# A change to a kernel

A Trainium2 kernel in Tile. Each change is traced through the code before it is run; then its result is given, and at the end why.

## The inputs

From the reference program:

~~~python
D_MODEL = 2048
BATCH = 1
SEQ = 512
DEPTH = 1
DN_HEADS = D_MODEL // 256
DN_HEAD_DIM = 128
DN_DIM = DN_HEADS * DN_HEAD_DIM
CONV_WIDTH = 4
CHUNK = 64
DF_HEADS = D_MODEL // 512
DF_HEAD_DIM = 128
DF_DIM = DF_HEADS * 2 * DF_HEAD_DIM
Q_BLOCK = 128
NUM_BUCKETS = 32
MAX_DISTANCE = 128
D_FF = 4 * D_MODEL
IN_COLS = 4 * DN_DIM + 2 * DN_HEADS + 3 * DF_DIM
MIX_WIDTH = DN_DIM + DF_DIM
kernel_name = "hybrid_gdn_diffattn_block"
_drawn_inputs = setup_inputs
def setup_inputs(seed: int = 0) -> dict:
    key = jax.random.key(seed)
    ks = jax.random.split(key, 20)
    f32 = jnp.float32
    nrm = lambda k, shape, s: jax.random.normal(k, shape, f32) * s
    x = jax.random.normal(ks[0], (BATCH, SEQ, D_MODEL), f32)
    attn_norm = 1.0 + nrm(ks[1], (DEPTH, D_MODEL), 0.02)
    w_in = nrm(ks[2], (DEPTH, D_MODEL, IN_COLS), D_MODEL ** -0.5)
    conv_w = nrm(ks[3], (DEPTH, CONV_WIDTH, 3 * DN_DIM), CONV_WIDTH ** -0.5)
    a_log = jnp.log(jax.random.uniform(ks[4], (DEPTH, DN_HEADS), f32, 1.0, 16.0))
    dt = jnp.exp(jax.random.uniform(ks[5], (DEPTH, DN_HEADS), f32, math.log(1e-3), math.log(1e-1)))
    dt_bias = dt + jnp.log(-jnp.expm1(-dt))
    dn_norm = 1.0 + nrm(ks[6], (DEPTH, DN_HEAD_DIM), 0.02)
    lambda_q1 = nrm(ks[7], (DEPTH, DF_HEAD_DIM), 0.1)
    lambda_k1 = nrm(ks[8], (DEPTH, DF_HEAD_DIM), 0.1)
    lambda_q2 = nrm(ks[9], (DEPTH, DF_HEAD_DIM), 0.1)
    lambda_k2 = nrm(ks[10], (DEPTH, DF_HEAD_DIM), 0.1)
    df_norm = 1.0 + nrm(ks[11], (DEPTH, 2 * DF_HEAD_DIM), 0.02)
    rel_bias = nrm(ks[12], (NUM_BUCKETS, DF_HEADS), 0.2)
    w_o = nrm(ks[13], (DEPTH, MIX_WIDTH, D_MODEL), MIX_WIDTH ** -0.5)
    mlp_norm = 1.0 + nrm(ks[14], (DEPTH, D_MODEL), 0.02)
    w_up = nrm(ks[15], (DEPTH, D_MODEL, D_FF), D_MODEL ** -0.5)
    w_down = nrm(ks[16], (DEPTH, D_FF, D_MODEL), D_FF ** -0.5)
    final_norm = 1.0 + nrm(ks[17], (D_MODEL,), 0.02)
    return {"x": x, "attn_norm": attn_norm, "w_in": w_in, "conv_w": conv_w,
            "a_log": a_log, "dt_bias": dt_bias, "dn_norm": dn_norm,
            "lambda_q1": lambda_q1, "lambda_k1": lambda_k1,
            "lambda_q2": lambda_q2, "lambda_k2": lambda_k2, "df_norm": df_norm,
            "rel_bias": rel_bias, "w_o": w_o, "mlp_norm": mlp_norm,
            "w_up": w_up, "w_down": w_down, "final_norm": final_norm}
def setup_inputs(seed=0):
    import zlib
    import numpy as np
    out = dict(_drawn_inputs(seed))
    spreads = {}
    factors = {'dn_norm': 7.644,
     'lambda_k1': 3.53,
     'lambda_q2': 3.444,
     'df_norm': 5.601,
     'mlp_norm': 3.393,
     'final_norm': 2.819}
    for name, (base, spread) in spreads.items():
        noise = np.random.default_rng([zlib.crc32(name.encode()), seed]).standard_normal(out[name].shape)
        drawn = base * np.exp(spread * noise) if base else spread * noise
        out[name] = __import__('jax').numpy.asarray(drawn.astype(out[name].dtype))
    for name, factor in factors.items():
        out[name] = (out[name] * factor).astype(out[name].dtype)
    return out
~~~

## The kernel

This version passes the check below. Parts that the changes do not touch are left out, as marked.

~~~python
import math
from contextlib import ExitStack, nullcontext
import numpy as np
import concourse.bass as bass
import concourse.tile as tile
from concourse import mybir
from concourse._compat import with_exitstack
from concourse.masks import make_identity
F32 = mybir.dt.float32
F32R = mybir.dt.float32r
AF = mybir.ActivationFunctionType
ALU = mybir.AluOpType
AX = mybir.AxisListType.X
P = 128
S = 512
NT = S // P
D = 2048
KD = D // P
NH = 8
NF = 4
DFF = 8192
NB = 32
NEG = -1.0e30
@with_exitstack
def hybrid_block(ctx: ExitStack, tc: tile.TileContext, x, attn_norm, w_in, conv_w, a_log, dt_bias,
                 dn_norm, lq1, lk1, lq2, lk2, df_norm, rel_bias, w_o, mlp_norm, w_up, w_down,
                 final_norm, onehot, out):
    nc = tc.nc
    V, A, G, T = nc.vector, nc.scalar, nc.gpsimd, nc.tensor
    cp = ctx.enter_context(tc.tile_pool(name="cp", bufs=1))
    mp = ctx.enter_context(tc.tile_pool(name="mp", bufs=1))
    bp = ctx.enter_context(tc.tile_pool(name="bp", bufs=1))
    dp = ctx.enter_context(tc.tile_pool(name="dp", bufs=1, space=bass.MemoryType.DRAM))
    ps = ctx.enter_context(tc.tile_pool(name="ps", bufs=8, space=bass.MemoryType.PSUM))
    BUFS = {"g": 21, "u": 16, "raw": 7, "hi": 3, "lo": 3}
    uid = [0]
    def big(tag, shape, dt=F32, nm=None):
        uid[0] += 1
        return bp.tile(shape, dt, tag=tag, bufs=BUFS[tag], name=f"{nm or tag}_{uid[0]}")
    def small(n, nm="sm", dt=F32):
        uid[0] += 1
        return mp.tile([P, n], dt, tag=f"small{n}", bufs=8, name=f"{nm}_{uid[0]}")
    def bank():
        uid[0] += 1
        return ps.tile([P, 512], F32, tag="p", bufs=8, name=f"p_{uid[0]}")
    acc = sps = bank
    def flat(t):
        return t.rearrange("p c s -> p (c s)")
    def quad(t):
        return t.rearrange("p (c s) -> p c s", c=NT)
    xt = []
    for t in range(NT):
        row = []
        for i in range(2):
            z = big("g", [P, 2, 512], nm="x")
            (nc.sync if i else A).dma_start(out=flat(z), in_=x[0, t * P:(t + 1) * P, i * 1024:(i + 1) * 1024])
            row += [z[:, 0, :], z[:, 1, :]]
        xt.append(row)
    ident = cp.tile([P, P], F32, name="ident")
    make_identity(nc, ident)
    ones = cp.tile([P, P], F32, name="ones")
    G.memset(ones, 1.0)
    upper = cp.tile([P, P], F32, name="upper")
    G.affine_select(upper, ones, [[1, P]], ALU.is_ge, 0.0, base=0, channel_multiplier=-1)
    slow = cp.tile([P, P], F32, name="slow")
    G.affine_select(slow, ones, [[-1, P]], ALU.is_gt, 0.0, base=0, channel_multiplier=1)
    flip = cp.tile([P, P], F32, name="flip")
    G.affine_select(flip, ones, [[1, P]], ALU.is_equal, 0.0, base=-(P - 1), channel_multiplier=1)
    mhalf = cp.tile([P, 16], F32, name="mhalf")
    G.memset(mhalf, -0.5)
    vrow = cp.tile([39, P], F32, name="vrow")
# ... lines 72 to 74 left out
    crow = cp.tile([96, P], F32, name="crow")
# ... lines 76 to 78 left out
    vec = cp.tile([P, 39], F32, name="vec")
# ... lines 80 to 82 left out
    cw = cp.tile([P, 96], F32, name="cw")
    V.tensor_scalar(cw, pc[:, 0:96], 0.5, None, op0=ALU.mult)
    g_attn, g_mlp, g_dn = vec[:, 0:16], vec[:, 16:32], vec[:, 32:33]
    g_df = cp.tile([P, 2], F32, name="g_df")
    lam_init = 0.8 - 0.6 * math.exp(-0.3 * 0)
    V.tensor_scalar(g_df, vec[:, 33:35], 1.0 - lam_init, None, op0=ALU.mult)
    alb = cp.tile([P, 16], F32, name="alb")
    A.dma_start(out=alb[:, 0:8], in_=bass.AP(a_log.tensor, a_log.offset, [[0, P], [1, 8]]))
    A.dma_start(out=alb[:, 8:16], in_=bass.AP(dt_bias.tensor, dt_bias.offset, [[0, P], [1, 8]]))
    ea = cp.tile([P, 8], F32, name="ea")
    A.activation(ea, alb[:, 0:8], AF.Exp)
    lp = cp.tile([P, 2], F32, name="lp")
    V.tensor_mul(lp[:, 0:1], vec[:, 35:36], vec[:, 36:37])
    V.tensor_mul(lp[:, 1:2], vec[:, 37:38], vec[:, 38:39])
    plam = sps()
    T.matmul(plam[:, 0:2], lhsT=ones, rhs=lp, start=True, stop=True)
    le = cp.tile([P, 2], F32, name="le")
    A.activation(le, plam[:, 0:2], AF.Exp)
    lam = cp.tile([P, 1], F32, name="lam")
    V.scalar_tensor_tensor(lam, le[:, 0:1], lam_init, le[:, 1:2], op0=ALU.add, op1=ALU.subtract)
    rb = cp.tile([P, NF], F32, name="rb")
    G.memset(rb, 0.0)
    G.memset(rb[32:33, :], NEG)
    A.dma_start(out=rb[0:NB, :], in_=rel_bias)
    oh = big("g", [P, 383], nm="oh")
    A.dma_start(out=oh, in_=onehot)
    prb = sps()
    T.matmul(prb[:NF, :383], lhsT=rb, rhs=oh, start=True, stop=True)
    rrow = big("g", [NF, 383], nm="rrow")
    V.tensor_copy(rrow, prb[:NF, :383])
    rscr = dp.tile([NF, 383], F32, name="rscr")
    A.dma_start(out=rscr, in_=rrow)
    def rsqrt(dst, src, n, scale, eps):
        t = small(n, "rs")
        G.tensor_scalar(t, src, scale, eps, op0=ALU.mult, op1=ALU.add)
        G.tensor_tensor(dst, t, mhalf[:, 0:n], op=ALU.pow)
    def load_w(src, shape, chain=True):
        raw = big("raw", [P, int(np.prod(shape[1:]))])
        with tc.issue_after(last_load[0].ins) if last_load[0] else nullcontext():
            d = nc.sync.dma_start(out=raw.rearrange("p (k n) -> p k n", k=shape[1]), in_=src)
        if chain:
            last_load[0] = d
        return raw
    last_load = [None]
    def parts(raw, k, tags=("hi", "lo")):
        n = raw.shape[1]
        hi, lo = (big(t, [P, n], F32R) for t in tags)
        A.activation(hi, raw, AF.Copy)
        V.tensor_sub(lo, raw, hi.bitcast(F32))
        return tuple(z.rearrange("p (k n) -> p k n", k=k) for z in (hi, lo))
    def split(src, shape, tags=("hi", "lo")):
        return parts(load_w(src, shape), shape[1], tags)
    def split_rows(psrc, scale):
        u = big("u", [P, 2, 512], F32R)
        hi, lo = u[:, 0, :], u[:, 1, :]
        if scale is None:
            A.activation(hi, psrc, AF.Copy)
            V.tensor_sub(lo, psrc, hi.bitcast(F32))
        else:
            A.activation(hi, psrc, AF.Identity, scale=scale)
            V.scalar_tensor_tensor(lo, psrc, scale, hi.bitcast(F32), op0=ALU.mult, op1=ALU.subtract)
        return hi, lo
    def to_feature_major(rows, rstd, scales):
        r = []
        for q in range(4):
            rq = []
            for t in range(NT):
                if t % 2 == 0:
                    z = big("g", [P, 2, 512], nm="un")
                V.tensor_scalar(z[:, t % 2, :], rows[t][q], rstd[t], None, op0=ALU.mult)
                rq.append(z[:, t % 2, :])
            for k in range(4 * q, 4 * q + 4):
                pt = bank()
                for t in range(NT):
                    T.transpose(pt[:, t * P:(t + 1) * P], rq[t][:, (k % 4) * P:(k % 4 + 1) * P], ident)
                r.append(split_rows(pt, scales[:, k:k + 1]))
        return r
    def sumsq(src, col, on_act):
        junk = big("g", [P, 512], nm="junk")
        if on_act:
            A.activation(junk, src, AF.Square, accum_out=col)
        else:
            V.scalar_tensor_tensor(junk, src, 1.0, src, op0=ALU.mult, op1=ALU.mult, accum_out=col)
    def rms_col(ss, eps):
        tot = small(1, "tot")
        V.tensor_reduce(tot, ss, axis=AX, op=ALU.add)
        rs = small(1, "rstd")
        rsqrt(rs, tot, 1, 1.0 / D, eps)
        return rs
    def rms_rows(rows, eps, on_act=(True, True, True, True)):
        r = []
        for t in range(NT):
            ss = small(4, "ss")
            for q in range(4):
                sumsq(rows[t][q], ss[:, q:q + 1], on_act[q])
            r.append(rms_col(ss, eps))
        return r
    def cols_steps(po, w, col, act):
        for u in range(2):
            hi, lo = split(w[u * 1024:(u + 1) * 1024, col:col + P].rearrange("(k p) n -> p k n", p=P), [P, 8, P])
            for j in range(8):
                k = u * 8 + j
                ah, al = act[k]
                T.matmul(po, lhsT=hi[:, j, :], rhs=ah, start=k == 0, stop=False)
                T.matmul(po, lhsT=hi[:, j, :], rhs=al, start=False, stop=False)
                T.matmul(po, lhsT=lo[:, j, :], rhs=ah, start=False, stop=k == KD - 1)
            yield
    def gemm_cols(w, col, act):
        po = acc()
        for _ in cols_steps(po, w, col, act):
            pass
        return po
    def gemm_rows(w, row0, nk, col, n, act):
        po = [acc() for _ in range(NT)]
        per = max(j for j in range(1, 1024 // n + 1) if nk % j == 0)
        for u in range(nk // per):
            r0 = row0 + u * per * P
            hi, lo = split(w[r0:r0 + per * P, col:col + n].rearrange("(k p) n -> p k n", p=P), [P, per, n])
            for j in range(per):
                k = u * per + j
                ah, al = act[k]
                for t in range(NT):
                    o = po[t][:, 0:n]
                    st = slice(t * P, (t + 1) * P)
                    T.matmul(o, lhsT=ah[:, st], rhs=hi[:, j, :], start=k == 0, stop=False)
                    T.matmul(o, lhsT=ah[:, st], rhs=lo[:, j, :], start=False, stop=False)
                    T.matmul(o, lhsT=al[:, st], rhs=hi[:, j, :], start=False, stop=k == nk - 1)
        return po
    uT = to_feature_major(xt, rms_rows(xt, 1e-6, (True, False, True, False)), g_attn)
    W = w_in[0]
    C_Z, C_DQ, C_DK, C_DV = 3072, 4112, 5136, 6160
    sz = [big("g", [P, 2, NT, P], nm="sz") for _ in range(4)]
    ab = cp.tile([P, NT, 16], F32, name="ab")
    for lo_h, nh in ((0, 3), (3, 3), (6, 2)):
        n = nh * P + (16 if lo_h == 6 else 0)
        po = gemm_rows(W, 0, KD, C_Z + lo_h * P, n, uT)
        for t in range(NT):
            th = big("g", [P, nh * P], nm="th")
            A.activation(th, po[t][:, 0:nh * P], AF.Tanh, scale=0.5)
            for i in range(nh):
                hd = lo_h + i
                V.scalar_tensor_tensor(sz[hd // 2][:, hd % 2, t, :], th[:, i * P:(i + 1) * P], 1.0,
                                       po[t][:, i * P:(i + 1) * P], op0=ALU.add, op1=ALU.mult)
            if lo_h == 6:
                V.tensor_copy(ab[:, t, :], po[t][:, nh * P:nh * P + 16])
    NS = NH * NT
    beta = cp.tile([P, NH, NT], F32, name="beta")
    gg = cp.tile([P, NH, NT], F32, name="gg")
    bv = ab[:, :, 0:8].rearrange("p t h -> p h t")
    av = ab[:, :, 8:16].rearrange("p t h -> p h t")
    def s32(nm):
        uid[0] += 1
        return mp.tile([P, NH, NT], F32, tag="s32", bufs=6, name=f"{nm}_{uid[0]}")
# ... lines 236 to 251 left out
    for c in (13, 11, 9, 7, 5, 3, 1):
        V.tensor_mul(dd, dd, s2)
        V.tensor_scalar(dd, dd, 1.0 / c, None, op0=ALU.add)
    V.scalar_tensor_tensor(dd, ex, 2.0, dd, op0=ALU.mult, op1=ALU.mult)
    V.tensor_scalar(xa, xa, 0.0, None, op0=ALU.max)
    V.tensor_add(dd, dd, xa)
    V.scalar_tensor_tensor(gg, dd, -1.0, ea.unsqueeze(2).to_broadcast([P, NH, NT]), op0=ALU.mult, op1=ALU.mult)
    ggf = gg.rearrange("p h t -> p (h t)")
    dec = cp.tile([P, 3, NH, NT], F32, name="dec")
    for i, m in enumerate((upper, slow, ones)):
        pg = sps()
        T.matmul(pg[:, 0:NS], lhsT=m, rhs=ggf, start=True, stop=True)
        A.activation(dec[:, i].rearrange("p h t -> p (h t)"), pg[:, 0:NS], AF.Exp)
    def conv_silu(po, tile_i, dst):
        z = big("g", [P, 2, 512], nm="cv")
        c, th = z[:, 0, :], z[:, 1, :]
        A.activation(c, po, AF.Identity, scale=cw[:, 72 + tile_i:73 + tile_i])
        for sft in (1, 2, 3):
            j = 3 - sft
            V.scalar_tensor_tensor(c[:, sft:], po[:, 0:512 - sft], cw[:, 24 * j + tile_i:24 * j + tile_i + 1],
                                   c[:, sft:], op0=ALU.mult, op1=ALU.add)
        A.activation(th, c, AF.Tanh)
        V.scalar_tensor_tensor(dst, quad(th), 1.0, quad(c), op0=ALU.add, op1=ALU.mult)
    def bc(col, n=P):
        return col.unsqueeze(2).to_broadcast([P, NT, n])
    def b4(nm):
        return big("g", [P, 8, P], nm=nm)
    def delta_proj(b):
        heads = (2 * b, 2 * b + 1)
        h0 = heads[0]
        hs = slice(h0, h0 + 2)
        kq = []
        vT = b4("vT")
        for i, hd in enumerate(heads):
            t = b4("kq").rearrange("p (c a) s -> p c a s", a=2)
            conv_silu(gemm_cols(W, 1024 + hd * P, uT), 8 + hd, t[:, :, 0, :])
            conv_silu(gemm_cols(W, hd * P, uT), hd, t[:, :, 1, :])
            conv_silu(gemm_cols(W, 2048 + hd * P, uT), 16 + hd, vT[:, 4 * i:4 * i + 4, :])
            kq.append(t)
        idx = [(i, c, 4 * i + c) for i in range(2) for c in range(NT)]
        nrm = small(16, "nrm")
        dm, pT = b4("dm"), b4("pT")
# ... lines 294 to 329 left out
        G.affine_select(pT, pT, [[0, 8], [1, P]], ALU.is_ge, 0.0, base=0, channel_multiplier=-1)
        for i in range(2):
            for c2 in range(2):
                pq = sps()
                n = 4 * i + 2 * c2
                for e in range(2):
                    c = 2 * c2 + e
                    T.matmul(pq[:, e * 256:(e + 1) * 256], lhsT=kq[i][:, c, 0, :],
                             rhs=kq[i][:, c, :, :].rearrange("p a s -> p (a s)"), start=True, stop=True)
                    V.scalar_tensor_tensor(dm[:, n + e, :], pq[:, e * 256:e * 256 + P], bkn2[:, n + e:n + e + 1],
                                           dm[:, n + e, :], op0=ALU.mult, op1=ALU.mult)
                V.tensor_tensor(pT[:, n:n + 2, :], pq.rearrange("p (a b s) -> p a b s", a=2, b=2)[:, :, 1, :],
                                pT[:, n:n + 2, :], op=ALU.mult)
        mscr = dp.tile([8, 4, 32, 32], F32, name=f"mscr_{h0}")
        tscr = dp.tile([8, 4, 32, 32], F32, name=f"tscr_{h0}")
        for b in range(4):
            A.dma_start(out=mscr[:, b].rearrange("c r s -> r c s"), in_=dm[32 * b:32 * b + 32, :, 32 * b:32 * b + 32])
        L = big("raw", [P, 1024], nm="L")
        for r in range(4):
            A.dma_start(out=L[32 * r:32 * r + 32, :], in_=mscr.rearrange("c b r s -> (c b) (r s)"))
        V.memset(L[:, 0:1024:33], -1.0)
        Lv = L.rearrange("p (r s) -> p r s", r=32)
        work = big("raw", [P, 4, 256], nm="X")
        X = work[:, 0, :].rearrange("p (r s) -> p r s", r=8)
        G.memset(X, 0.0)
        for r in range(4):
            G.memset(X[32 * r:32 * r + 32].rearrange("p r s -> p (r s)")[:, 8 * r:8 * r + 232:33], 1.0)
        for c in range(30, -1, -1):
            n = 32 - c
            tmp = work[:, 1 + c % 2, 0:8 * n].rearrange("p (r s) -> p r s", r=8)
            V.tensor_tensor(tmp, X[:, :, c:32], Lv[:, c:32, c].unsqueeze(1).to_broadcast([P, 8, n]), op=ALU.mult)
            V.tensor_reduce(X[:, :, c:c + 1], tmp, axis=AX, op=ALU.add, negate=True)
        tw = tscr.rearrange("c b (q r) s -> q (c b) (r s)", q=4)
        for r in range(4):
            A.dma_start(out=tw[r], in_=X[32 * r:32 * r + 32].rearrange("p r s -> p (r s)"))
        return dict(heads=heads, kq=kq, vb=vT, dm=dm, pT=pT, tscr=tscr, nbe=nbe, qn=qn1)
    def delta_scan(heads, kq, vb, dm, pT, tscr, nbe, qn):
        t0 = b4("t0")
# ... lines 368 to 370 left out
        ut = b4("ut")
# ... lines 372 to 377 left out
        R = b4("R")
# ... lines 379 to 410 left out
        for i, hd in enumerate(heads):
# ... lines 412 to 417 left out
        for c in range(NT):
            w = b4("scan")
            for i, hd in enumerate(heads):
# ... lines 421 to 436 left out
                if c < NT - 1:
# ... lines 438 to 443 left out
                    state[i] = S1
                p4 = sps()
                T.matmul(p4[:, 0:P], lhsT=pT[:, n, :], rhs=y, start=True, stop=True)
                if c == 0:
                    A.activation(o[:, n, :], p4[:, 0:P], AF.Copy)
                else:
                    V.tensor_add(o[:, n, :], p4[:, 0:P], o[:, n, :])
                A.activation(junk, o[:, n, :], AF.Square, accum_out=oss[:, n:n + 1])
        q2, fac = small(8, "q2"), small(8, "fac")
        V.tensor_mul(q2, qn, qn)
        V.tensor_mul(q2, q2, oss)
        rsqrt(fac, q2, 8, 1.0 / P, 1e-6)
        V.scalar_tensor_tensor(fac, fac, 0.5, qn, op0=ALU.mult, op1=ALU.mult)
        yt = big("g", [P, 2, 512], nm="yt")
        for i, hd in enumerate(heads):
            for c in range(NT):
                n = 4 * i + c
                V.scalar_tensor_tensor(o[:, n, :], o[:, n, :], fac[:, n:n + 1], sz[hd // 2][:, i, c, :], op0=ALU.mult, op1=ALU.mult)
            py = sps()
            for c in range(NT):
                T.transpose(py[:, c * P:(c + 1) * P], o[:, 4 * i + c, :], ident)
            A.activation(yt[:, i, :], py, AF.Identity, scale=g_dn)
        nc.sync.dma_start(out=yscr[heads[0] // 2], in_=flat(yt))
    yscr = [dp.tile([P, 1024], F32, name=f"yscr_{i}") for i in range(KD // 2)]
    before = None
    for b in range(NH // 2):
        now = delta_proj(b)
        if before:
            delta_scan(**before)
        before = now
    delta_scan(**before)
    def attention(hd, vt, voff):
        qT, kT = big("g", [P, 2, 512], nm="dq"), big("g", [P, 2, 512], nm="dk")
        for m in range(2):
            A.activation(kT[:, m, :], gemm_cols(W, C_DK + (2 * hd + m) * P, uT), AF.Copy)
            A.activation(qT[:, m, :], gemm_cols(W, C_DQ + (2 * hd + m) * P, uT), AF.Copy, scale=P ** -0.5)
        on = big("g", [P, NT, 256], nm="on")
        for i in range(NT):
            nk = (i + 1) * P
            far = max(nk - 256, 0)
            bs = bias[:, hd, 256 - (nk - far):256]
            ee, sm = big("g", [P, 2, 512], nm="e"), []
            for m in range(2):
                pl = sps()
                T.matmul(pl[:, 0:nk], lhsT=qT[:, m, i * P:(i + 1) * P], rhs=kT[:, m, 0:nk], start=True, stop=True)
                e = ee[:, m, :]
                V.tensor_add(e[:, far:nk], pl[:, far:nk], bs)
                if far:
                    A.activation(e[:, 0:far], pl[:, 0:far], AF.Copy)
                nm = small(1, "nm")
                V.tensor_reduce(nm, e[:, 0:nk], axis=AX, op=ALU.max, negate=True)
                s = small(1, "s")
                A.activation(e[:, 0:nk], e[:, 0:nk], AF.Exp, bias=nm, accum_out=s)
                sm.append(s)
            rs = [small(1, "r0"), small(1, "r1")]
            V.reciprocal(rs[0], sm[0])
            V.reciprocal(rs[1], sm[1])
            nl = small(1, "nl")
            V.scalar_tensor_tensor(nl, rs[1], -1.0, sm[0], op0=ALU.mult, op1=ALU.mult)
            V.tensor_mul(nl, nl, lam)
            V.scalar_tensor_tensor(ee[:, 0, 0:nk], ee[:, 1, 0:nk], nl, ee[:, 0, 0:nk], op0=ALU.mult, op1=ALU.add)
            pt = sps()
            for kb in range(i + 1):
                T.transpose(pt[:, kb * P:(kb + 1) * P], ee[:, 0, kb * P:(kb + 1) * P], ident)
            z = big("g", [P, 2, 512], nm="at")
            at, junk = z[:, 0, :], z[:, 1, 0:256]
            A.activation(at[:, 0:nk], pt[:, 0:nk], AF.Copy)
            po = sps()
            for kb in range(i + 1):
                T.matmul(po[:, 0:256], lhsT=at[:, kb * P:(kb + 1) * P], rhs=vt[kb][:, voff:voff + 256],
                         start=kb == 0, stop=kb == i)
            ot = on[:, i, :]
            A.activation(ot, po[:, 0:256], AF.Identity, scale=rs[0])
            ss = small(1, "ss1")
            A.activation(junk, ot, AF.Square, accum_out=ss)
            rstd = small(1, "rstd1")
            rsqrt(rstd, ss, 1, 1.0 / 256, 1e-5)
            V.tensor_scalar(ot, ot, rstd, None, op0=ALU.mult)
        yt = big("g", [P, 2, 512], nm="yt")
        for f in range(2):
            py = sps()
            for i in range(NT):
                T.transpose(py[:, i * P:(i + 1) * P], on[:, i, f * P:(f + 1) * P], ident)
            A.activation(yt[:, f, :], py, AF.Identity, scale=g_df[:, f:f + 1])
        nc.sync.dma_start(out=yscr[NH // 2 + hd], in_=flat(yt))
    bias = None
    for pair in range(2):
        po = gemm_rows(W, 0, KD, C_DV + pair * 512, 512, uT)
        vt = []
        for t in range(NT):
            if t % 2 == 0:
                z = big("g", [P, 2, 512], nm="dv")
            A.activation(z[:, t % 2, :], po[t], AF.Copy)
            vt.append(z[:, t % 2, :])
        if bias is None:
            hank = big("raw", [P, 2, 512], nm="hank")
            with tc.issue_after(last_load[0].ins):
                nc.sync.dma_start(out=hank.rearrange("p i (a b) -> p (i a) b", a=2),
                                  in_=bass.AP(rscr.tensor, rscr.offset, [[1, P], [383, NF], [1, 256]]))
            bias = big("g", [P, NF, 256], nm="bias")
            for i in range(2):
                pb = bank()
                T.matmul(pb, lhsT=flip, rhs=hank[:, i, :], start=True, stop=True)
                V.tensor_copy(bias[:, 2 * i:2 * i + 2, :].rearrange("p a b -> p (a b)"), pb)
        attention(2 * pair, vt, 0)
        attention(2 * pair + 1, vt, 256)
    def half_tile():
        return big("g", [P, 2, 2, 256], nm="hf")
    def two(src):
        z = big("g", [P, 2, 2, 256], F32R, nm="op")
        A.activation(z[:, 0], src, AF.Copy)
        V.tensor_sub(z[:, 1], src, z[:, 0].bitcast(F32))
        return z[:, 0], z[:, 1]
    def seven_steps(left, f):
        a11, a21, a12, a22 = left[0][:, 0], left[0][:, 1], left[1][:, 0], left[1][:, 1]
        f["a12"] = two(a12)
        yield
        f["a11"] = two(a11)
        z = big("g", [P, 2, 2, 256], nm="s12")
        s1, s2 = z[:, 0], z[:, 1]
        V.tensor_add(s1, a21, a22)
        yield
# ... lines 566 to 579 left out
        yield
    def product(bank, fac, wts, first, last_):
        (ah, al), (bh, bl) = fac, wts
        for k in range(2):
            for t in range(2):
                st = slice(t * P, (t + 1) * P)
                T.matmul(bank[t], lhsT=ah[:, k, st], rhs=bh[:, k, :], start=first and k == 0, stop=False, skip_group_check=True)
                T.matmul(bank[t], lhsT=ah[:, k, st], rhs=bl[:, k, :], start=False, stop=False, skip_group_check=True)
                T.matmul(bank[t], lhsT=al[:, k, st], rhs=bh[:, k, :], start=False, stop=last_ and k == 1, skip_group_check=True)
    def block_steps(f, w, row0, rows):
        for p in range(2):
            def quarter(i, j):
                r0, c0 = row0 + 256 * i, 1024 * j + 512 * p
                return load_w(w[r0:r0 + 256, c0:c0 + 512].rearrange("(k p) n -> p k n", p=P), [P, 2, 512])
            def add(bank, half, cg, op=ALU.add):
                for t in range(2):
                    dst = rows[2 * half + t][cg]
                    if op == ALU.add:
                        V.tensor_add(dst, bank[t], dst)
                    else:
                        V.tensor_sub(dst, dst, bank[t])
            def pair():
                return [acc(), acc()]
            b21, b11, b12, b22 = quarter(1, 0), quarter(0, 0), quarter(0, 1), quarter(1, 1)
            Y = pair()
            product(Y, f["a12"], parts(b21, 2), True, True)
            add(Y, 0, p)
            yield
            X = pair()
            product(X, f["a11"], parts(b11, 2), True, False)
            add(X, 0, p)
            yield
            t1 = b11
            V.tensor_sub(t1, b12, b11)
            Z = pair()
            product(Z, f["s1"], parts(t1, 2), True, False)
            add(Z, 1, p + 2)
            yield
            t2 = t1
            V.tensor_sub(t2, b22, t1)
            product(X, f["s2"], parts(t2, 2), False, False)
            add(X, 0, p + 2)
            yield
            product(Z, f["s4"], parts(b22, 2), False, True)
            add(Z, 0, p + 2)
            yield
            t3 = b12
            V.tensor_sub(t3, b22, b12)
            product(X, f["s3"], parts(t3, 2), False, True)
            add(X, 1, p)
            add(X, 1, p + 2)
            yield
            t4 = b21
            V.tensor_sub(t4, t2, b21)
            Y = pair()
            product(Y, f["a22"], parts(t4, 2), True, True)
            add(Y, 1, p, ALU.subtract)
            yield
    mixT = []
    for b in range(KD // 2):
        yt = load_w(yscr[b].rearrange("p (k n) -> p k n", k=2), [P, 2, 512], b < 6).rearrange("p (k n) -> p k n", k=2)
        mixT += [split_rows(yt[:, k, :], None) for k in range(2)]
    h = [[None] * 4 for _ in range(NT)]
    ss = [small(4, "ss") for _ in range(NT)]
    for cgp in range(4):
        po = gemm_rows(w_o[0], 0, KD, cgp * 512, 512, mixT)
        for i in range(2):
            xr = load_w(x[0, 2 * i * P:2 * (i + 1) * P, cgp * 512:(cgp + 1) * 512].rearrange("(t p) n -> p t n", p=P), [P, 2, 512])
            for t in (2 * i, 2 * i + 1):
                if cgp % 2 == 0:
                    z = big("g", [P, 2, 512], nm="h")
                    h[t][cgp], h[t][cgp + 1] = z[:, 0, :], z[:, 1, :]
                V.tensor_add(h[t][cgp], po[t], xr[:, (t % 2) * 512:(t % 2 + 1) * 512])
                sumsq(h[t][cgp], ss[t][:, cgp:cgp + 1], True)
    uT = to_feature_major(h, [rms_col(ss[t], 1e-6) for t in range(NT)], g_mlp)
    NBLK = DFF // 512
    def up_steps(b, j, left):
        z = half_tile()
        for k in range(2):
            po = sps()
            yield from cols_steps(po, w_up[0], (4 * b + 2 * j + k) * P, uT)
            r = big("g", [P, 512], nm="relu")
            A.activation(r, po, AF.Relu)
            A.activation(z[:, :, k, :], r.rearrange("p (i s) -> p i s", i=2), AF.Square)
        left.append(z)
    def run(g, n=None):
        for i, _ in enumerate(g):
            if n is not None and i + 1 >= n:
                return
    def up(b, j):
        return up_steps(b, j, lefts[b]) if b < NBLK else iter(())
    lefts = [[] for _ in range(NBLK)]
    facs = [{} for _ in range(NBLK)]
# ... lines 673 to 676 left out
    for b in range(NBLK - 2):
        down = block_steps(facs[b], w_down[0], 512 * b, h)
        for p in range(2):
            ups = up(b + 1, 1) if p == 0 else up(b + 2, 0)
            fac = seven_steps(lefts[b + 1], facs[b + 1]) if p == 1 else iter(())
            for i in range(7):
                next(down)
                next(fac, None)
                if i % 2 == 0:
                    next(ups, None)
            run(ups)
    gfin = []
    for i in range(2):
        z = big("raw", [P, 2, 512], nm="gfin")
        with tc.issue_after(last_load[0].ins):
            nc.sync.dma_start(out=flat(z), in_=bass.AP(final_norm.tensor, final_norm.offset + i * 1024, [[0, P], [1, 1024]]))
        gfin += [z[:, 0, :], z[:, 1, :]]
    down = block_steps(facs[NBLK - 2], w_down[0], 512 * (NBLK - 2), h)
    ups = up(NBLK - 1, 1)
    for i in range(7):
        next(down)
        if i % 2 == 0:
            next(ups, None)
    run(ups)
    lft = lefts[NBLK - 1]
    fac = [[two(lft[j][:, i]) for i in range(2)] for j in range(2)]
    wts = {}
    def plain_steps(t):
        for cg in range(4):
            po = bank()
            for j in range(2):
                if (cg, j) not in wts:
                    r0 = 512 * (NBLK - 1) + 256 * j
                    wts[cg, j] = split(w_down[0, r0:r0 + 256, cg * 512:(cg + 1) * 512].rearrange("(k p) n -> p k n", p=P),
                                       [P, 2, 512], ("u", "u"))
                bh, bl = wts[cg, j]
                ah, al = fac[j][t // 2]
                st = slice((t % 2) * P, (t % 2 + 1) * P)
                for k in range(2):
                    T.matmul(po, lhsT=ah[:, k, st], rhs=bh[:, k, :], start=j == 0 and k == 0, stop=False)
                    T.matmul(po, lhsT=ah[:, k, st], rhs=bl[:, k, :], start=False, stop=False)
                    T.matmul(po, lhsT=al[:, k, st], rhs=bh[:, k, :], start=False, stop=j == 1 and k == 1)
            V.tensor_add(h[t][cg], po, h[t][cg])
            yield
    steps = [plain_steps(t) for t in range(NT)]
    for i in range(7):
        next(down)
        next(steps[0 if i < 4 else 1], None)
    for _ in down:
        pass
    for t in range(NT):
        run(steps[t])
        ss = small(4, "ss")
        for q in range(4):
            sumsq(h[t][q], ss[:, q:q + 1], True)
            V.tensor_mul(h[t][q], h[t][q], gfin[q])
        rs = rms_col(ss, 1e-6)
        for q in range(4):
            if q % 2:
                A.activation(h[t][q], h[t][q], AF.Copy, scale=rs)
            else:
                V.tensor_scalar(h[t][q], h[t][q], rs, None, op0=ALU.mult)
            nc.sync.dma_start(out=out[0, t * P:(t + 1) * P, q * 512:(q + 1) * 512], in_=h[t][q])
def _onehot():
    import math as m
    oh = np.zeros((128, 383), np.float32)
    for t in range(383):
        rel = 255 - t
        if rel < 0:
            oh[32, t] = 1.0
            continue
        b = rel if rel < 16 else min(31, 16 + int(m.log(rel / 16) / m.log(8) * 16))
        oh[b, t] += 1.0
        oh[31, t] -= 1.0
    return oh
_INS = ['x', 'attn_norm', 'w_in', 'conv_w', 'a_log', 'dt_bias', 'dn_norm', 'lambda_q1', 'lambda_k1',
        'lambda_q2', 'lambda_k2', 'df_norm', 'rel_bias', 'w_o', 'mlp_norm', 'w_up', 'w_down', 'final_norm']
def kernel(**inputs):
# ... lines 755 to 758 left out
    for name in _INS + ["onehot"]:
        a = _onehot() if name == "onehot" else np.ascontiguousarray(inputs[name])
        arrays[f"in_{name}_dram"] = a
        args.append(nc.dram_tensor(f"in_{name}_dram", a.shape, mybir.dt.from_np(a.dtype), kind="ExternalInput").ap())
    args.append(nc.dram_tensor("out_0_dram", (1, S, D), F32, kind="ExternalOutput").ap())
# ... lines 764 to 768 left out
~~~

## The check

Each version is built for the chip and then run in the instruction-level simulator with its race detector on. The run must end, and the outputs must be finite and agree with the reference within bounds. A version can fail by a data race, a semaphore race, a deadlock, NaN or inf, wrong values, a read of memory that it has not written, or a refusal by the build. The simulator fills memory that was never written with NaN and refuses most reads of bytes that still belong to an earlier tile. Tile gives a tile its slot at its first write; tiles of one tag take their slots in the order in which the code first writes them, while other ready work may be reordered; a deadlock over slots is found when the kernel is built.

## Change 1, to the kernel above

~~~diff
--- before.py
+++ after.py
@@ -31,8 +31,8 @@
     mp = ctx.enter_context(tc.tile_pool(name="mp", bufs=1))
     bp = ctx.enter_context(tc.tile_pool(name="bp", bufs=1))
     dp = ctx.enter_context(tc.tile_pool(name="dp", bufs=1, space=bass.MemoryType.DRAM))
-    ps = ctx.enter_context(tc.tile_pool(name="ps", bufs=8, space=bass.MemoryType.PSUM))
-    BUFS = {"g": 21, "u": 16, "raw": 7, "hi": 3, "lo": 3}
+    ps = ctx.enter_context(tc.tile_pool(name="ps", bufs=1, space=bass.MemoryType.PSUM))
+    BUFS = {"p": 11, "w": 9, "m": 2, "u": 16, "raw": 6, "hi": 3, "lo": 3}
     uid = [0]
     def big(tag, shape, dt=F32, nm=None):
         uid[0] += 1
@@ -40,10 +40,13 @@
     def small(n, nm="sm", dt=F32):
         uid[0] += 1
         return mp.tile([P, n], dt, tag=f"small{n}", bufs=8, name=f"{nm}_{uid[0]}")
+    def acc():
+        uid[0] += 1
+        return ps.tile([P, 512], F32, tag="acc", bufs=4, name=f"acc_{uid[0]}")
     def bank():
         uid[0] += 1
-        return ps.tile([P, 512], F32, tag="p", bufs=8, name=f"p_{uid[0]}")
-    acc = sps = bank
+        return ps.tile([P, 512], F32, tag="s", bufs=4, name=f"s_{uid[0]}")
+    sps = bank
     def flat(t):
         return t.rearrange("p c s -> p (c s)")
     def quad(t):
@@ -52,7 +55,7 @@
     for t in range(NT):
         row = []
         for i in range(2):
-            z = big("g", [P, 2, 512], nm="x")
+            z = big("p", [P, 2, 512], nm="x")
             (nc.sync if i else A).dma_start(out=flat(z), in_=x[0, t * P:(t + 1) * P, i * 1024:(i + 1) * 1024])
             row += [z[:, 0, :], z[:, 1, :]]
         xt.append(row)
@@ -104,11 +107,11 @@
     G.memset(rb, 0.0)
     G.memset(rb[32:33, :], NEG)
     A.dma_start(out=rb[0:NB, :], in_=rel_bias)
-    oh = big("g", [P, 383], nm="oh")
+    oh = big("m", [P, 383], nm="oh")
     A.dma_start(out=oh, in_=onehot)
     prb = sps()
     T.matmul(prb[:NF, :383], lhsT=rb, rhs=oh, start=True, stop=True)
-    rrow = big("g", [NF, 383], nm="rrow")
+    rrow = big("m", [NF, 383], nm="rrow")
     V.tensor_copy(rrow, prb[:NF, :383])
     rscr = dp.tile([NF, 383], F32, name="rscr")
     A.dma_start(out=rscr, in_=rrow)
@@ -148,7 +151,7 @@
             rq = []
             for t in range(NT):
                 if t % 2 == 0:
-                    z = big("g", [P, 2, 512], nm="un")
+                    z = big("w", [P, 2, 512], nm="un")
                 V.tensor_scalar(z[:, t % 2, :], rows[t][q], rstd[t], None, op0=ALU.mult)
                 rq.append(z[:, t % 2, :])
             for k in range(4 * q, 4 * q + 4):
@@ -158,7 +161,7 @@
                 r.append(split_rows(pt, scales[:, k:k + 1]))
         return r
     def sumsq(src, col, on_act):
-        junk = big("g", [P, 512], nm="junk")
+        junk = big("m", [P, 512], nm="junk")
         if on_act:
             A.activation(junk, src, AF.Square, accum_out=col)
         else:
@@ -192,15 +195,17 @@
         for _ in cols_steps(po, w, col, act):
             pass
         return po
-    def gemm_rows(w, row0, nk, col, n, act):
-        po = [acc() for _ in range(NT)]
+    def gemm_rows(w, row0, nk, col, n, act, banks=acc):
+        po = [banks() for _ in range(NT)]
         per = max(j for j in range(1, 1024 // n + 1) if nk % j == 0)
         for u in range(nk // per):
             r0 = row0 + u * per * P
+            if callable(act):
+                act(u * per)
             hi, lo = split(w[r0:r0 + per * P, col:col + n].rearrange("(k p) n -> p k n", p=P), [P, per, n])
             for j in range(per):
                 k = u * per + j
-                ah, al = act[k]
+                ah, al = act(k) if callable(act) else act[k]
                 for t in range(NT):
                     o = po[t][:, 0:n]
                     st = slice(t * P, (t + 1) * P)
@@ -211,13 +216,13 @@
     uT = to_feature_major(xt, rms_rows(xt, 1e-6, (True, False, True, False)), g_attn)
     W = w_in[0]
     C_Z, C_DQ, C_DK, C_DV = 3072, 4112, 5136, 6160
-    sz = [big("g", [P, 2, NT, P], nm="sz") for _ in range(4)]
+    sz = [big("w", [P, 2, NT, P], nm="sz") for _ in range(4)]
     ab = cp.tile([P, NT, 16], F32, name="ab")
     for lo_h, nh in ((0, 3), (3, 3), (6, 2)):
         n = nh * P + (16 if lo_h == 6 else 0)
-        po = gemm_rows(W, 0, KD, C_Z + lo_h * P, n, uT)
+        po = gemm_rows(W, 0, KD, C_Z + lo_h * P, n, uT, bank if lo_h == 3 else acc)
         for t in range(NT):
-            th = big("g", [P, nh * P], nm="th")
+            th = big("w", [P, nh * P], nm="th")
             A.activation(th, po[t][:, 0:nh * P], AF.Tanh, scale=0.5)
             for i in range(nh):
                 hd = lo_h + i
@@ -263,7 +268,7 @@
         T.matmul(pg[:, 0:NS], lhsT=m, rhs=ggf, start=True, stop=True)
         A.activation(dec[:, i].rearrange("p h t -> p (h t)"), pg[:, 0:NS], AF.Exp)
     def conv_silu(po, tile_i, dst):
-        z = big("g", [P, 2, 512], nm="cv")
+        z = big("p", [P, 2, 512], nm="cv")
         c, th = z[:, 0, :], z[:, 1, :]
         A.activation(c, po, AF.Identity, scale=cw[:, 72 + tile_i:73 + tile_i])
         for sft in (1, 2, 3):
@@ -275,7 +280,7 @@
     def bc(col, n=P):
         return col.unsqueeze(2).to_broadcast([P, NT, n])
     def b4(nm):
-        return big("g", [P, 8, P], nm=nm)
+        return big("p" if nm in ("kq", "vT", "dm", "pT") else "w", [P, 8, P], nm=nm)
     def delta_proj(b):
         heads = (2 * b, 2 * b + 1)
         h0 = heads[0]
@@ -344,12 +349,12 @@
         tscr = dp.tile([8, 4, 32, 32], F32, name=f"tscr_{h0}")
         for b in range(4):
             A.dma_start(out=mscr[:, b].rearrange("c r s -> r c s"), in_=dm[32 * b:32 * b + 32, :, 32 * b:32 * b + 32])
-        L = big("raw", [P, 1024], nm="L")
+        L = big("m", [P, 1024], nm="L")
         for r in range(4):
             A.dma_start(out=L[32 * r:32 * r + 32, :], in_=mscr.rearrange("c b r s -> (c b) (r s)"))
         V.memset(L[:, 0:1024:33], -1.0)
         Lv = L.rearrange("p (r s) -> p r s", r=32)
-        work = big("raw", [P, 4, 256], nm="X")
+        work = big("m", [P, 4, 256], nm="X")
         X = work[:, 0, :].rearrange("p (r s) -> p r s", r=8)
         G.memset(X, 0.0)
         for r in range(4):
@@ -454,7 +459,7 @@
         V.tensor_mul(q2, q2, oss)
         rsqrt(fac, q2, 8, 1.0 / P, 1e-6)
         V.scalar_tensor_tensor(fac, fac, 0.5, qn, op0=ALU.mult, op1=ALU.mult)
-        yt = big("g", [P, 2, 512], nm="yt")
+        yt = ut.rearrange("p (i c) s -> p i (c s)", i=2)
         for i, hd in enumerate(heads):
             for c in range(NT):
                 n = 4 * i + c
@@ -463,7 +468,7 @@
             for c in range(NT):
                 T.transpose(py[:, c * P:(c + 1) * P], o[:, 4 * i + c, :], ident)
             A.activation(yt[:, i, :], py, AF.Identity, scale=g_dn)
-        nc.sync.dma_start(out=yscr[heads[0] // 2], in_=flat(yt))
+        nc.sync.dma_start(out=yscr[heads[0] // 2], in_=yt.rearrange("p i s -> p (i s)"))
     yscr = [dp.tile([P, 1024], F32, name=f"yscr_{i}") for i in range(KD // 2)]
     before = None
     for b in range(NH // 2):
@@ -473,16 +478,16 @@
         before = now
     delta_scan(**before)
     def attention(hd, vt, voff):
-        qT, kT = big("g", [P, 2, 512], nm="dq"), big("g", [P, 2, 512], nm="dk")
+        qT, kT = big("p", [P, 2, 512], nm="dq"), big("p", [P, 2, 512], nm="dk")
         for m in range(2):
             A.activation(kT[:, m, :], gemm_cols(W, C_DK + (2 * hd + m) * P, uT), AF.Copy)
             A.activation(qT[:, m, :], gemm_cols(W, C_DQ + (2 * hd + m) * P, uT), AF.Copy, scale=P ** -0.5)
-        on = big("g", [P, NT, 256], nm="on")
+        on = big("w", [P, NT, 256], nm="on")
         for i in range(NT):
             nk = (i + 1) * P
             far = max(nk - 256, 0)
             bs = bias[:, hd, 256 - (nk - far):256]
-            ee, sm = big("g", [P, 2, 512], nm="e"), []
+            ee, sm = big("w", [P, 2, 512], nm="e"), []
             for m in range(2):
                 pl = sps()
                 T.matmul(pl[:, 0:nk], lhsT=qT[:, m, i * P:(i + 1) * P], rhs=kT[:, m, 0:nk], start=True, stop=True)
@@ -505,7 +510,7 @@
             pt = sps()
             for kb in range(i + 1):
                 T.transpose(pt[:, kb * P:(kb + 1) * P], ee[:, 0, kb * P:(kb + 1) * P], ident)
-            z = big("g", [P, 2, 512], nm="at")
+            z = big("w", [P, 2, 512], nm="at")
             at, junk = z[:, 0, :], z[:, 1, 0:256]
             A.activation(at[:, 0:nk], pt[:, 0:nk], AF.Copy)
             po = sps()
@@ -519,28 +524,28 @@
             rstd = small(1, "rstd1")
             rsqrt(rstd, ss, 1, 1.0 / 256, 1e-5)
             V.tensor_scalar(ot, ot, rstd, None, op0=ALU.mult)
-        yt = big("g", [P, 2, 512], nm="yt")
+        yt = big("w", [P, 2, 512], nm="yt")
         for f in range(2):
             py = sps()
             for i in range(NT):
                 T.transpose(py[:, i * P:(i + 1) * P], on[:, i, f * P:(f + 1) * P], ident)
             A.activation(yt[:, f, :], py, AF.Identity, scale=g_df[:, f:f + 1])
-        nc.sync.dma_start(out=yscr[NH // 2 + hd], in_=flat(yt))
+        nc.sync.dma_start(out=yscr[NH // 2 + hd], in_=yt.rearrange("p i s -> p (i s)"))
     bias = None
     for pair in range(2):
         po = gemm_rows(W, 0, KD, C_DV + pair * 512, 512, uT)
         vt = []
         for t in range(NT):
             if t % 2 == 0:
-                z = big("g", [P, 2, 512], nm="dv")
+                z = big("p", [P, 2, 512], nm="dv")
             A.activation(z[:, t % 2, :], po[t], AF.Copy)
             vt.append(z[:, t % 2, :])
         if bias is None:
-            hank = big("raw", [P, 2, 512], nm="hank")
+            hank = big("m", [P, 2, 512], nm="hank")
             with tc.issue_after(last_load[0].ins):
                 nc.sync.dma_start(out=hank.rearrange("p i (a b) -> p (i a) b", a=2),
                                   in_=bass.AP(rscr.tensor, rscr.offset, [[1, P], [383, NF], [1, 256]]))
-            bias = big("g", [P, NF, 256], nm="bias")
+            bias = big("p", [P, NF, 256], nm="bias")
             for i in range(2):
                 pb = bank()
                 T.matmul(pb, lhsT=flip, rhs=hank[:, i, :], start=True, stop=True)
@@ -548,9 +553,9 @@
         attention(2 * pair, vt, 0)
         attention(2 * pair + 1, vt, 256)
     def half_tile():
-        return big("g", [P, 2, 2, 256], nm="hf")
+        return big("p", [P, 2, 2, 256], nm="hf")
     def two(src):
-        z = big("g", [P, 2, 2, 256], F32R, nm="op")
+        z = big("w", [P, 2, 2, 256], F32R, nm="op")
         A.activation(z[:, 0], src, AF.Copy)
         V.tensor_sub(z[:, 1], src, z[:, 0].bitcast(F32))
         return z[:, 0], z[:, 1]
@@ -559,7 +564,7 @@
         f["a12"] = two(a12)
         yield
         f["a11"] = two(a11)
-        z = big("g", [P, 2, 2, 256], nm="s12")
+        z = big("m", [P, 2, 2, 256], nm="s12")
         s1, s2 = z[:, 0], z[:, 1]
         V.tensor_add(s1, a21, a22)
         yield
@@ -598,20 +603,18 @@
                         V.tensor_add(dst, bank[t], dst)
                     else:
                         V.tensor_sub(dst, dst, bank[t])
-            def pair():
-                return [acc(), acc()]
             b21, b11, b12, b22 = quarter(1, 0), quarter(0, 0), quarter(0, 1), quarter(1, 1)
-            Y = pair()
+            Y = [bank(), bank()]
             product(Y, f["a12"], parts(b21, 2), True, True)
             add(Y, 0, p)
             yield
-            X = pair()
+            X = [acc(), acc()]
             product(X, f["a11"], parts(b11, 2), True, False)
             add(X, 0, p)
             yield
             t1 = b11
             V.tensor_sub(t1, b12, b11)
-            Z = pair()
+            Z = [acc(), acc()]
             product(Z, f["s1"], parts(t1, 2), True, False)
             add(Z, 1, p + 2)
             yield
@@ -631,23 +634,26 @@
             yield
             t4 = b21
             V.tensor_sub(t4, t2, b21)
-            Y = pair()
+            Y = [bank(), bank()]
             product(Y, f["a22"], parts(t4, 2), True, True)
             add(Y, 1, p, ALU.subtract)
             yield
-    mixT = []
-    for b in range(KD // 2):
-        yt = load_w(yscr[b].rearrange("p (k n) -> p k n", k=2), [P, 2, 512], b < 6).rearrange("p (k n) -> p k n", k=2)
-        mixT += [split_rows(yt[:, k, :], None) for k in range(2)]
+    mixT = {}
+    def mix(k):
+        if k not in mixT:
+            yt = load_w(yscr[k // 2].rearrange("p (k n) -> p k n", k=2), [P, 2, 512]).rearrange("p (k n) -> p k n", k=2)
+            for i in range(2):
+                mixT[k + i] = split_rows(yt[:, i, :], None)
+        return mixT[k]
     h = [[None] * 4 for _ in range(NT)]
     ss = [small(4, "ss") for _ in range(NT)]
     for cgp in range(4):
-        po = gemm_rows(w_o[0], 0, KD, cgp * 512, 512, mixT)
+        po = gemm_rows(w_o[0], 0, KD, cgp * 512, 512, mix, bank if cgp % 2 else acc)
         for i in range(2):
             xr = load_w(x[0, 2 * i * P:2 * (i + 1) * P, cgp * 512:(cgp + 1) * 512].rearrange("(t p) n -> p t n", p=P), [P, 2, 512])
             for t in (2 * i, 2 * i + 1):
                 if cgp % 2 == 0:
-                    z = big("g", [P, 2, 512], nm="h")
+                    z = big("p", [P, 2, 512], nm="h")
                     h[t][cgp], h[t][cgp + 1] = z[:, 0, :], z[:, 1, :]
                 V.tensor_add(h[t][cgp], po[t], xr[:, (t % 2) * 512:(t % 2 + 1) * 512])
                 sumsq(h[t][cgp], ss[t][:, cgp:cgp + 1], True)
@@ -658,7 +664,7 @@
         for k in range(2):
             po = sps()
             yield from cols_steps(po, w_up[0], (4 * b + 2 * j + k) * P, uT)
-            r = big("g", [P, 512], nm="relu")
+            r = big("m", [P, 512], nm="relu")
             A.activation(r, po, AF.Relu)
             A.activation(z[:, :, k, :], r.rearrange("p (i s) -> p i s", i=2), AF.Square)
         left.append(z)
@@ -685,12 +691,6 @@
                 if i % 2 == 0:
                     next(ups, None)
             run(ups)
-    gfin = []
-    for i in range(2):
-        z = big("raw", [P, 2, 512], nm="gfin")
-        with tc.issue_after(last_load[0].ins):
-            nc.sync.dma_start(out=flat(z), in_=bass.AP(final_norm.tensor, final_norm.offset + i * 1024, [[0, P], [1, 1024]]))
-        gfin += [z[:, 0, :], z[:, 1, :]]
     down = block_steps(facs[NBLK - 2], w_down[0], 512 * (NBLK - 2), h)
     ups = up(NBLK - 1, 1)
     for i in range(7):
@@ -724,6 +724,12 @@
         next(steps[0 if i < 4 else 1], None)
     for _ in down:
         pass
+    gfin = []
+    for i in range(2):
+        z = big("raw", [P, 2, 512], nm="gfin")
+        with tc.issue_after(last_load[0].ins):
+            nc.sync.dma_start(out=flat(z), in_=bass.AP(final_norm.tensor, final_norm.offset + i * 1024, [[0, P], [1, 1024]]))
+        gfin += [z[:, 0, :], z[:, 1, :]]
     for t in range(NT):
         run(steps[t])
         ss = small(4, "ss")
~~~

### Trace

1. Diff in order.
 - BUFS: "g" 21 splits into "p" 11, "w" 9, "m" 2; "raw" 7 to 6; PSUM tag "p" 8 splits into "acc" 4 and "s" 4.
 - Retags: x, cv, dq/dk, dv, bias, hf, h and the four named b4 tiles to "p"; un, sz, th, other b4, on, e, at, attention yt, `two` to "w"; oh, rrow, junk, L, X work, hank, s12, relu to "m".
 - gemm_rows gains `banks` and a callable `act`; one z group and odd cgp use `bank`.
 - delta_scan's yt becomes a view of `ut`; two stores flatten with rearrange.
 - block_steps: Y in "s", X and Z in "acc".
 - mixT becomes a lazy dict behind `mix(k)`; every yscr load is now chained.
 - gfin loads move after the last `down`.

2. Space. Before, 21+16+7 slots of 4 KiB plus 6 of 4 KiB make 50. After, 11+9+2+16+6+6 = 50. The largest tile under each new tag is 4 KiB, e.g. `work` [P, 4, 256]. No growth. PSUM stays 8 banks of 2 KiB.

3. Names. Is a "g" key still used? Every printed `big("g"` is in a hunk. The left-out lines of delta_proj, delta_scan, seven_steps and kernel are not guessed at. In block_steps, `bank()` resolves to the outer function, since only `product` and the inner `add` have a parameter of that name. `acc` exists before gemm_rows takes it as default.

4. Tag "p", start and delta. x takes 8 of 11 and is last read in to_feature_major. One delta_proj keeps vT, kq0, kq1, dm, pT: 5. proj(1) precedes scan(0), so 5+5 live plus one rotating cv = 11. Each cv is read only by its own conv_silu, so the next cv waits for already issued work. proj(2) follows scan(0), which ends the first five. It fits exactly.

5. Tag "w", delta. sz holds 4 through the first scan. to_feature_major needs 2 un per q, before sz is written; th rotates. Scan prints t0, ut, R and a `scan` tile per c, with `state[i] = S1` perhaps carried over: 3+2 = 5, plus 4 = 9. Where `o`, S1 and junk live is left out, so this is as far as the printed lines go.

6. yt on `ut`. "p (i c) s -> p i (c s)" with i=2 turns [P,8,128] into [P,2,512], contiguous. Could the write damage `o` if it shared bytes? For i=0 the write covers blocks 0..3, after the transposes of o blocks 0..3; i=1 reads blocks 4..7. Even that aliasing survives. Earlier reads of ut are tracked accesses, and the store reads the view. Harmless.

7. Tag "m". oh and rrow overlap at most as two. L and work fill both slots; the next L needs only the previous proj's finished reads. hank waits for proj(3)'s L, whose release needs earlier weight loads only, so the SP queue does not wait on itself. During the MLP s12 holds one slot over some steps and relu rotates in the other: its two ACT instructions are adjacent. No third long-lived "m" tile is printed.

8. Attention. "p": dv 2, bias 1, dq and dk 2 = 5, with room for a following pair. "w": on, e, at, yt, all below 9 and sz gone.

9. mix. n=512 gives per = 1024//512 = 2. At u=0 `act(0)` loads yscr[0] and fills 0 and 1; `act(1)` finds its entry. Middle, u=4: 8 and 9 from yscr[4]. Last, u=7: 14 and 15 from yscr[7]. cgp 1..3 find all 16. The 16 "u" slots are freed by attention(3)'s last read of uT, earlier in code. Can chaining yscr[6], yscr[7] make a cycle? Their stores on SP depend on attention, whose loads are earlier in the chain, and the stores carry no chain edge. The DRAM tile dependency makes the read wait for the write's completion. Only latency changes.

10. h and half tiles, "p": h 8, leaving 3. At p=1 of block b live are lefts[b+1] (2) and lefts[b+2][0] (1): 11. At the next p=0, up(b+2,1) is written after seven_steps used lefts[b+1]. Exact fit again.

11. PSUM. gemm_rows takes four of one tag. In block_steps X and Z occupy four "acc" over steps 1..5; the next p's X comes after both `add(X, 1, ...)` at step 5. "s" carries Y (2) and one open up accumulator: 3 of 4. The next Y, a step later, can reuse the previous Y after its adds. Accumulators own full banks, so start flags do not clear each other. plain_steps finishes its po within one `next`.

12. Tag "w" in the MLP. The seven names a12, a11, s1, s2, s4, s3, a22 hold 7. At p=1 each down step retires one just before seven_steps makes the matching next operand; two spare slots absorb skew.

13. The tail. Before p=1 of the last block_steps, `fac = [[two(...)` writes four "w" tiles while all 7 operands of facs[NBLK-2] are live: 11 against 9. Does this deadlock? Tiles 1 and 2 take the free slots. Tile 3, fac[1][0], needs a12's slot, whose last reader is down p=1 step 0, later in code. That step needs raw quarters, hi/lo, Y in "s" and h: nothing from fac and no new "w" tile. Other ready work may be placed first, so it runs, a12 is released, tile 3 is written. Tile 4 needs a11, released by step 1, which needs X in "acc". plain step t=0 needs tiles 1 and 3 only, and stands after down step 0. If it holds an "s" bank and wts in "u", down step 1 uses neither. Steps t=2,3, needing tile 4, run after down. No cycle closes.

14. raw at 6. The last p holds four quarters, leaving 2 for the wts loads, each released by its split; the 16 wts tiles fill "u" after uT's last read, in the fourth `next(ups, None)` before `run(ups)`. All wts are loaded in steps[0]'s four trips. gfin then takes 2 raw slots after `down` is exhausted, and no later raw load exists. It is written before `V.tensor_mul(h[t][q], h[t][q], gfin[q])`. Clean.

15. Weighing. Arithmetic is unchanged and operands keep legal memories, so the danger is slots. The riskiest is step 13, 11 tiles over 9 slots, closed by down's step `product(Y, f["a12"], parts(b21, 2), True, True)` depending on nothing in fac. The scan's five "w" slots rest partly on unseen lines. The forecast is a pass, with a slot deadlock as the remaining risk.

Verdict before the run: it passes the check (chance of passing: 84 in 100).

### Result

The version passed the check.

## Why change 1 passed

A near version deadlocked:

~~~text
DeadlockException: Deadlock detected!
Tile junk_2905_17212 (needed by I-17213, InstActivation from kernel.py::166) is waiting for a slot of tag 'm' of pool 'bp' (bufs=2); all of that tag's slots are held by gfin_2841_16901, gfin_2842_16903.
If the tiles on a line above must be live at the same time, raise bufs= for their tag or give some of them another tag.
  line 770, in kernel: with tile.TileContext(nc) as tc:
~~~

From that version to this one:

~~~diff
--- before.py
+++ after.py
@@ -699,10 +699,4 @@
             next(ups, None)
     run(ups)
-    gfin = []
-    for i in range(2):
-        z = big("m", [P, 2, 512], nm="gfin")
-        with tc.issue_after(last_load[0].ins):
-            nc.sync.dma_start(out=flat(z), in_=bass.AP(final_norm.tensor, final_norm.offset + i * 1024, [[0, P], [1, 1024]]))
-        gfin += [z[:, 0, :], z[:, 1, :]]
     lft = lefts[NBLK - 1]
     fac = [[two(lft[j][:, i]) for i in range(2)] for j in range(2)]
@@ -731,4 +725,10 @@
     for _ in down:
         pass
+    gfin = []
+    for i in range(2):
+        z = big("raw", [P, 2, 512], nm="gfin")
+        with tc.issue_after(last_load[0].ins):
+            nc.sync.dma_start(out=flat(z), in_=bass.AP(final_norm.tensor, final_norm.offset + i * 1024, [[0, P], [1, 1024]]))
+        gfin += [z[:, 0, :], z[:, 1, :]]
     for t in range(NT):
         run(steps[t])
~~~

The tight place is the tail: `"m": 2` must serve every `junk` of `sumsq`, while the two `gfin` tiles stay live over the last loop. This version writes `z = big("raw", [P, 2, 512], nm="gfin")` after `for _ in down: pass`. By then the quarters are finished, and `steps[0]` has loaded all 8 `wts` pairs in its four trips. No later line asks for a "raw" tile, so 2 of the 6 slots can stay held to the end, and "m" is left to `junk`.

The near version had `big("m", ..., nm="gfin")`. Its message has both "m" slots held by the two gfin tiles and `junk_2905_17212` waiting. The loop closes the circle: `sumsq(h[t][q], ...)` writes a junk before `V.tensor_mul(h[t][q], h[t][q], gfin[q])`, and each gfin tile is read until t=3. The first junk therefore waits for reads that stand behind it. The rule is that a slot is freed only after its tile's last access; the message and the build's slot check supply it. The tag was decisive; whether "raw" at the earlier place would also build is not run.

The other tight count, 7 + 4 operands on 9 "w" slots, drains because the remaining steps of `down` write no new "w" tile.

On a chip. No chip run of this version is shown, and a pass in the simulator leaves that open.

The trace in hindsight. The forecast was right. Step 14 decided the place where the near version broke: 2 gfin tiles in "raw" and no later "raw" load. It did not name the competing danger, `junk` in "m" at the tail; step 7 treated "m" only up to the MLP's `s12` and `relu`. Step 13's recount holds: 7 live operands and 4 new tiles on 9 slots, with tile 3 waiting only for `f["a12"]`. The pass settles that doubt, and also step 5's scan tiles and step 9's chained `yscr` loads. Steps 5, 7 and 12 lean on left-out lines of `delta_scan`, `delta_proj` and `seven_steps`, and step 6 on unseen aliasing of `o`.

To carry over. When one large tag is split into small pools, list for each new tag the tiles held to the end of the kernel and check that a slot remains for every later scratch tile of that tag, above all one written before the held tiles' last read.
